# A change to a kernel

A Trainium2 kernel in Tile. Each change is traced through the code before it is run; then its result is given, and at the end why.

## The inputs

From the reference program:

~~~python
D_MODEL = 1024
BATCH = 1
SEQ = 512
DEPTH = 1
HG_HEADS = 8
HG_DK = 128
HG_DV = 128
HG_WIDTH = HG_HEADS * HG_DK
HG_VWIDTH = HG_HEADS * HG_DV
HG_CHUNK = 64
NSA_HEADS = 16
NSA_KV = 4
NSA_GROUP = NSA_HEADS // NSA_KV
NSA_DH = 64
NSA_WIDTH = NSA_HEADS * NSA_DH
NSA_KVW = NSA_KV * NSA_DH
CMP_LEN = 32
CMP_STRIDE = 16
CMP_HIDDEN = 256
SEL_BLOCK = 64
SEL_TOPK = 16
WINDOW = 512
Q_BLOCK = 64
ROPE_THETA = 500000.0
ROPE_DIM = NSA_DH // 4
D_FF = 4 * D_MODEL
PLE_DIM = 256
EPS = 1e-6
NEG = -1e30
IN_SIZES = [HG_WIDTH, HG_WIDTH, HG_VWIDTH, HG_VWIDTH,
            NSA_WIDTH, 6 * NSA_KVW, 3 * NSA_HEADS,
            D_MODEL, D_MODEL]
N_IN = int(sum(IN_SIZES))
SPLIT_POINTS = [int(v) for v in np.cumsum(IN_SIZES)[:-1]]
kernel_name = "hybrid_hgrn2_nsa_sandwich_block"
_drawn_inputs = setup_inputs
def setup_inputs(seed: int = 0) -> dict:
    key = jax.random.key(seed)
    k = jax.random.split(key, 24)
    f32 = jnp.float32
    nrm = lambda kk, shape, sc: jax.random.normal(kk, shape, f32) * sc
    gain = lambda kk, n: 1.0 + 0.05 * jax.random.normal(kk, (DEPTH, n), f32)
    return {
        "x": nrm(k[0], (BATCH, SEQ, D_MODEL), 1.0),
        "p": nrm(k[1], (DEPTH, BATCH, SEQ, PLE_DIM), 1.0),
        "w_in": nrm(k[2], (DEPTH, D_MODEL, N_IN), D_MODEL ** -0.5),
        "w_branch_a": nrm(k[3], (DEPTH, HG_VWIDTH, D_MODEL), HG_VWIDTH ** -0.5),
        "w_branch_b": nrm(k[4], (DEPTH, NSA_WIDTH, D_MODEL), NSA_WIDTH ** -0.5),
        "w_out": nrm(k[5], (DEPTH, D_MODEL, D_MODEL), D_MODEL ** -0.5),
        "norm_pre_mix": gain(k[6], D_MODEL),
        "norm_post_mix": gain(k[7], D_MODEL),
        "norm_pre_mlp": gain(k[8], D_MODEL),
        "norm_post_mlp": gain(k[9], D_MODEL),
        "hg_lb_logits": nrm(k[10], (DEPTH + 1, HG_WIDTH), 0.5),
        "hg_gnorm": gain(k[11], HG_DV),
        "cmp_pe_k": nrm(k[12], (DEPTH, CMP_LEN, NSA_DH), 0.1),
        "cmp_pe_v": nrm(k[13], (DEPTH, CMP_LEN, NSA_DH), 0.1),
        "cmp_wk1": nrm(k[14], (DEPTH, CMP_LEN * NSA_DH, CMP_HIDDEN), (CMP_LEN * NSA_DH) ** -0.5),
        "cmp_wk2": nrm(k[15], (DEPTH, CMP_HIDDEN, NSA_DH), CMP_HIDDEN ** -0.5),
        "cmp_wv1": nrm(k[16], (DEPTH, CMP_LEN * NSA_DH, CMP_HIDDEN), (CMP_LEN * NSA_DH) ** -0.5),
        "cmp_wv2": nrm(k[17], (DEPTH, CMP_HIDDEN, NSA_DH), CMP_HIDDEN ** -0.5),
        "w_up": nrm(k[18], (DEPTH, D_MODEL, D_FF), D_MODEL ** -0.5),
        "w_down": nrm(k[19], (DEPTH, D_FF, D_MODEL), D_FF ** -0.5),
        "w_ple": nrm(k[20], (DEPTH, PLE_DIM, D_MODEL), PLE_DIM ** -0.5),
        "w_ple_gate": nrm(k[21], (DEPTH, D_MODEL, D_MODEL), D_MODEL ** -0.5),
        "norm_ple": gain(k[22], D_MODEL),
    }
def setup_inputs(seed=0):
    import zlib
    import numpy as np
    out = dict(_drawn_inputs(seed))
    spreads = {}
    factors = {'cmp_pe_k': 8.0}
    for name, (base, spread) in spreads.items():
        noise = np.random.default_rng([zlib.crc32(name.encode()), seed]).standard_normal(out[name].shape)
        drawn = base * np.exp(spread * noise) if base else spread * noise
        out[name] = jnp.asarray(drawn.astype(out[name].dtype))
    for name, factor in factors.items():
        out[name] = (out[name] * factor).astype(out[name].dtype)
    return out
~~~

## The kernel

This version passes the check below.

~~~python
from contextlib import ExitStack
import concourse.bass as bass
import concourse.tile as tile
from concourse import mybir
from concourse._compat import with_exitstack
import concourse._compat as _compat
def _warn_once_fixed(msg, *args, **kwargs):
    pass
_compat.warn_once_per_call_stack = _warn_once_fixed
_compat.log.warn_once_per_call_stack = _warn_once_fixed
try:
    import concourse.bass as _b
    _b.log.warn_once_per_call_stack = _warn_once_fixed
except Exception:
    pass
FT = mybir.dt.float32
FR = mybir.dt.float32r
BF = mybir.dt.bfloat16
U8 = mybir.dt.uint8
AF = mybir.ActivationFunctionType
OP = mybir.AluOpType
AX = mybir.AxisListType
PSUM = bass.MemoryType.PSUM
DRAM = bass.MemoryType.DRAM
T = 512
D = 1024
NT = 4
NK = 8
EPS = 1e-6
HG = 8
LEVELS = [1, 2, 4, 8, 16, 32, 64]
C_KC, C_VC, C_KS, C_VS, C_KW, C_VW = (5120 + 256 * i for i in range(6))
C_NQ, C_GATE, C_GA, C_GB = 4096, 6656, 6704, 7728
@with_exitstack
def hybrid_layer(ctx: ExitStack, tc: tile.TileContext, x, p, w_in, w_branch_a, w_branch_b, w_out,
                 norm_pre_mix, norm_post_mix, norm_pre_mlp, norm_post_mlp, hg_lb_logits, hg_gnorm,
                 cmp_pe_k, cmp_pe_v, cmp_wk1, cmp_wk2, cmp_wv1, cmp_wv2, w_up, w_down, w_ple,
                 w_ple_gate, norm_ple, c_ident, c_rope, c_masks, c_causal, c_cmask, out):
    nc = tc.nc
    pe, act, dve, pool, sp = nc.tensor, nc.scalar, nc.vector, nc.gpsimd, nc.sync
    x, p, out = x[0], p[0, 0], out[0]
    w_in, w_branch_a, w_branch_b, w_out = w_in[0], w_branch_a[0], w_branch_b[0], w_out[0]
    w_up, w_down, w_ple, w_ple_gate = w_up[0], w_down[0], w_ple[0], w_ple_gate[0]
    cmp_pe, cmp_w1, cmp_w2 = ((cmp_pe_k[0], cmp_pe_v[0]), (cmp_wk1[0], cmp_wv1[0]),
                              (cmp_wk2[0], cmp_wv2[0]))
    const = ctx.enter_context(tc.tile_pool(name="const", bufs=1))
    wpool = [tc.alloc_tile_pool(name="wts", bufs=3, side="right")]
    scr = ctx.enter_context(tc.tile_pool(name="scr", bufs=1, space=DRAM))
    def row_bcast(ap, n):
        return bass.AP(tensor=ap.tensor, offset=ap.offset, ap=[[0, 128], [1, n]])
    def k_rows(w, r0, nk, c0, n):
        return w[r0:r0 + nk * 128, c0:c0 + n].rearrange("(k p) c -> p k c", p=128)
    ident = const.tile([128, 128], FT, name="ident")
    identr = const.tile([128, 128], FR, name="identr")
    identb = const.tile([128, 128], BF, name="identb")
    half = const.tile([128, 4], FT, name="half")
    dve.memset(half, -0.5)
    def split(hi, lo, src, lo_eng=None):
        act.copy(hi, src)
        (lo_eng or dve).tensor_sub(lo, src, hi)
    rec, marks = [], []
    def mark(m, w=1.0):
        marks.append((m.ins, w + (marks[-1][1] if marks else 0.0)))
    def spread(scale=1.0):
        n = len(rec)
        for i, ins in enumerate(rec):
            pos = i / n * scale * marks[-1][1] if marks else 0
            after = next((a for a, w in marks if w >= pos), None)
            if after is not None and i:
                tc.add_manual_dep(ins, after.name, mybir.DependencyInfo(
                    mybir.DependencyClass.NoSync, mybir.DependencyReason.DATA), reason="spread")
        rec.clear()
        marks.clear()
    def mm3(ps, lh, ll, rh, rl, first, last):
        rec.append(pe.matmul(ps, lh, rh, start=first, stop=False).ins)
        pe.matmul(ps, lh, rl, start=False, stop=False)
        pe.matmul(ps, ll, rh, start=False, stop=last)
    lo_eng = [dve]
    wcount = [0]
    def weights(parts, shape):
        a, b = shape
        wts = wpool[wcount[0] % len(wpool)]
        wcount[0] += 1
        raw = wts.tile([128, 1024], FT, name="raw", tag="raw", bufs=2 if wts is wpool[0] else 1)[:, :a * b].rearrange(
            "p (a b) -> p a b", a=a)
        for src, (p0, p1), (a0, a1), (c0, c1) in parts:
            sp.dma_start(raw[p0:p1, a0:a1, c0:c1], src)
        hi = wts.tile([128, 1024], FR, name="whi", tag="whi")[:, :a * b].rearrange(
            "p (a b) -> p a b", a=a)
        lo = wts.tile([128, 1024], FR, name="wlo", tag="wlo")[:, :a * b].rearrange(
            "p (a b) -> p a b", a=a)
        split(hi, lo, raw, lo_eng[0])
        return hi, lo
    def w_simple(w, r0, nk, c0, n):
        return weights([(k_rows(w, r0, nk, c0, n), (0, 128), (0, nk), (0, n))], (nk, n))
    def job_t(w, c0, mov, psp, m=128):
        hi, lo = w_simple(w, 0, NK, c0, m)
        ps = psp.tile([128, 512], FT, name="ps", tag="main")
        for k in range(NK):
            mm3(ps[:m], hi[:, k], lo[:, k], mov[0][:, k], mov[1][:, k], k == 0, k == NK - 1)
        return ps
    def job_n(chunks, stat, psp, evac):
        for t in range(NT):
            ps = psp.tile([128, 512], FT, name="ps", tag="main")
            for k in range(NK):
                hi, lo = chunks[k // 4]
                s = slice(t * 128, t * 128 + 128)
                pe_first, pe_last = k == 0, k == NK - 1
                o = ps[:, :256]
                rec.append(pe.matmul(o, stat[0][:, k, s], hi[:, k % 4], start=pe_first, stop=False).ins)
                pe.matmul(o, stat[0][:, k, s], lo[:, k % 4], start=False, stop=False)
                pe.matmul(o, stat[1][:, k, s], hi[:, k % 4], start=False, stop=pe_last)
            evac(t, ps[:, :256])
    def n_chunks(w, cols):
        res = []
        for r in range(2):
            parts, c = [], 0
            for c0, n in cols:
                parts.append((k_rows(w, r * 512, 4, c0, n), (0, 128), (0, 4), (c, c + n)))
                c += n
            res.append(weights(parts, (4, c)))
        return res
    def rstd(dst, ss, eps, pool_):
        m = pool_.tile(list(ss.shape), FT, name="ms", tag="ms")
        dve.tensor_scalar(m, ss, 1.0 / D, eps, op0=OP.mult, op1=OP.add)
        pool.tensor_tensor(dst, m, half[:, :ss.shape[1]], op=OP.pow)
    def transpose4(psp, srcs, tag="tr"):
        ps = psp.tile([128, 512], FT, name="tr", tag=tag)
        for i, s in enumerate(srcs):
            pe.transpose(ps[:, i * 128:(i + 1) * 128], s, ident)
        return ps
    ut_pool = tc.alloc_tile_pool(name="ut", reuse_waits="tile", bufs=1)
    uh = ut_pool.tile([128, NK, 512], FR, name="uh")
    ul = ut_pool.tile([128, NK, 512], FR, name="ul")
    mainp = tc.alloc_tile_pool(name="mainp", reuse_waits="tile", bufs=2, space=PSUM)
    with tc.tile_pool(name="pre", reuse_waits="tile", bufs=2) as pre, \
            tc.tile_pool(name="prep", reuse_waits="tile", bufs=2, space=PSUM) as prep:
        xs = [pre.tile([128, D], FT, name="xt", bufs=4) for _ in range(NT)]
        wn = pre.tile([8, 128], FT, name="wn", bufs=1)
        wcol = pre.tile([128, 8], FT, name="wcol", bufs=1)
        sp.dma_start(xs[0], x[0:128])
        sp.dma_start(ident, c_ident)
        sp.dma_start(wn, norm_pre_mix[0].rearrange("(k c) -> k c", c=128))
        first_chunks = n_chunks(w_in, [(C_KS, 128), (C_VS, 128)])
        for t in range(1, NT):
            sp.dma_start(xs[t], x[t * 128:(t + 1) * 128])
        act.copy(identr, ident)
        dve.tensor_copy(identb, ident)
        pw_ = prep.tile([128, 512], FT, name="tr", tag="tr")
        pe.transpose(pw_[:, :8], wn, ident[:8, :8])
        dve.tensor_copy(wcol, pw_[:, :8])
        for t in range(NT):
            sq = pre.tile([128, D], FT, name="sq")
            ss = pre.tile([128, 1], FT, name="ss")
            rs = pre.tile([128, 1], FT, name="rs")
            act.activation(sq, xs[t], AF.Square, accum_out=ss)
            rstd(rs, ss, EPS, pre)
            un = pre.tile([128, D], FT, name="un")
            dve.tensor_scalar(un, xs[t], rs, None, op0=OP.mult)
            for g in range(2):
                ps = transpose4(prep, [un[:, (4 * g + i) * 128:(4 * g + i + 1) * 128] for i in range(4)])
                for i in range(4):
                    k = 4 * g + i
                    src, s = ps[:, i * 128:i * 128 + 128], slice(t * 128, t * 128 + 128)
                    act.activation(uh[:, k, s], src, AF.Copy, scale=wcol[:, k:k + 1])
                    dve.scalar_tensor_tensor(ul[:, k, s], src, wcol[:, k:k + 1], uh[:, k, s].bitcast(FT),
                                             op0=OP.mult, op1=OP.subtract)
    gA_d = scr.tile([8, 128, 512], FT, name="gA_d")
    gB_d = scr.tile([8, 128, 512], FT, name="gB_d")
    yh_d = scr.tile([128, 8, 512], FT, name="yh_d")
    yl_d = scr.tile([128, 8, 512], FT, name="yl_d")
    def gate_tanh(c0, dst, pl, m0, m1):
        for m in range(m0, m1):
            pb = job_t(w_in, c0 + m * 128, (uh, ul), mainp)
            tg = pl.tile([128, 512], FT, name="gt", tag="gt")
            act.activation(tg, pb, AF.Tanh, scale=0.5)
            act.dma_start(dst[m], tg)
    ns_keep = tc.alloc_tile_pool(name="nsk", reuse_waits="tile", bufs=1, side="right")
    bd = ns_keep.tile([128, 4, 64], FT, name="bd")
    pool.memset(bd, 0.0)
    vch = ns_keep.tile([128, 4, 128], FR, name="vch")
    gate = ns_keep.tile([128, NT, 48], FT, name="gate")
    cmask = ns_keep.tile([128, NT, 32], FT, name="cmask")
    sp.dma_start(cmask, c_cmask.rearrange("(t p) n -> p t n", p=128))
    valid = ns_keep.tile([128, NT], FT, name="valid")
    dve.memset(valid, 1.0)
    dve.tensor_scalar(valid[:, 0:1], cmask[:, 0, 0:1], 0.0, None, op0=OP.is_equal)
    rope = ns_keep.tile([128, NT, 32], FT, name="rope")
    sp.dma_start(rope, c_rope.rearrange("(t p) n -> p t n", p=128))
    causal = ns_keep.tile([128, 128], BF, name="causal")
    cf = ns_keep.tile([128, 128], FT, name="cf")
    sp.dma_start(cf, c_causal)
    dve.tensor_copy(causal, cf)
    cp = tc.alloc_tile_pool(name="cp", reuse_waits="tile", bufs=1)
    prp = tc.alloc_tile_pool(name="prp", reuse_waits="tile", bufs=2, space=PSUM)
    def main_ps():
        return mainp.tile([128, 512], FT, name="ps", tag="main")
    def cmp_ps():
        return prp.tile([128, 512], FT, name="cps", tag="cp")
    pets = []
    for b in range(2):
        pet = cp.tile([128, 16], FT, name=f"pet{b}")
        pen = cp.tile([16, 128], FT, name="pen")
        sp.dma_start(pen, cmp_pe[b].rearrange("(j two) d -> j (two d)", two=2))
        pp = cmp_ps()
        pe.transpose(pp[:, :16], pen, ident[:16, :16])
        act.copy(pet, pp[:, :16])
        pets.append(pet)
    def cmp_load(b):
        kcd = [cp.tile([128, 512], FT, name=f"kcd{g}", bufs=2) for g in range(4)]
        for gp in range(2):
            ps = job_t(w_in, (C_KC, C_VC)[b] + gp * 128, (uh, ul), mainp)
            for j in range(2):
                src = ps[j * 64:j * 64 + 64]
                act.copy(kcd[2 * gp + j][0:64], src)
                dve.tensor_copy(kcd[2 * gp + j][64:128, 0:511], src[:, 1:512])
        return kcd
    def cmp_core(b, kcd):
        pet = pets[b]
        ph = cmp_ps()
        for a in range(2):
            xh = cp.tile([128, 8, 4, 32], FR, name="xh", bufs=2)
            xl = cp.tile([128, 8, 4, 32], FR, name="xl", bufs=2)
            for g in range(4):
                xf = cp.tile([128, 8, 32], FT, name="xf", bufs=2)
                pool.memset(xf[:, :, 31:32], 0.0)
                kv = kcd[g].rearrange("p (n j two) -> p j n two", j=8, two=2)
                dve.tensor_add(xf[:, :, 0:31], kv[:, :, a:a + 31, 0],
                               pet[:, 8 * a:8 * a + 8, None].to_broadcast([128, 8, 31]))
                split(xh[:, :, g], xl[:, :, g], xf)
            for c in range(2):
                hi, lo = w_simple(cmp_w1[b], (2 * a + c) * 512, 4, 0, 256)
                for k in range(4):
                    J = 4 * c + k
                    mm3(ph[:, :256], xh[:, J].rearrange("p g n -> p (g n)"),
                        xl[:, J].rearrange("p g n -> p (g n)"), hi[:, k], lo[:, k],
                        a == 0 and J == 0, a == 1 and J == 7)
        return ph
    def cmp_out(b, ph):
        hx = cp.tile([128, 256], FT, name="hx")
        act.copy(hx, ph[:, :256])
        ht = cp.tile([128, 256], FT, name="ht")
        act.activation(ht, hx, AF.Square)
        dve.tensor_scalar(ht, ht, 0.044715, 1.0, op0=OP.mult, op1=OP.add)
        dve.tensor_mul(ht, ht, hx)
        act.activation(ht, ht, AF.Tanh, scale=0.7978845608028654)
        dve.scalar_tensor_tensor(ht, ht, 1.0, hx, op0=OP.add, op1=OP.mult)
        pt = cmp_ps()
        for i in range(2):
            pe.transpose(pt[:, i * 128:i * 128 + 128], ht[:, i * 128:i * 128 + 128], ident)
        hT = cp.tile([128, 2, 128], FT, name="hT")
        act.copy(hT, pt[:, :256].rearrange("p (a b) -> p a b", a=2))
        w2 = cp.tile([128, 2, 128], FT, name="w2")
        for i in range(2):
            sp.dma_start(w2[:, :, i * 64:i * 64 + 64],
                         cmp_w2[b].rearrange("(k p) c -> p k c", p=128))
        po = cmp_ps()
        if b == 0:
            for i in range(2):
                pe.matmul(po[:, :128], w2[:, i], hT[:, i], start=(i == 0), stop=(i == 1))
            pov = po[:, :128].rearrange("p (g n) -> p g n", g=4)
            for j in range(2):
                act.activation(bd[j * 64:j * 64 + 64, :, j * 32:j * 32 + 32],
                               pov[j * 64:j * 64 + 64], AF.Copy, scale=0.5)
        else:
            for g in range(4):
                for i in range(2):
                    pe.matmul(po[:32, g * 64:g * 64 + 64], hT[:, i, g * 32:g * 32 + 32],
                              w2[:, i, 0:64], start=(i == 0), stop=(i == 1))
            vc = cp.tile([32, 4, 64], FT, name="vc")
            act.activation(vc, po[:32, :256].rearrange("p (g d) -> p g d", g=4), AF.Copy, scale=0.5)
            for r in range(0, 128, 32):
                act.copy(vch[r:r + 32, :, 0:64], vc)
                dve.tensor_sub(vch[r:r + 32, :, 64:128], vc, vch[0:32, :, 0:64])
    def gate_job():
        pg = job_t(w_in, C_GATE, (uh, ul), mainp, m=48)
        gt = cp.tile([48, 512], FT, name="gt")
        act.activation(gt, pg[:48], AF.Tanh, scale=0.5)
        pp = cmp_ps()
        for t in range(NT):
            pe.transpose(pp[:, t * 48:t * 48 + 48], gt[:, t * 128:t * 128 + 128], ident[:48, :48])
        dve.tensor_scalar(gate, pp[:, :192].rearrange("p (t n) -> p t n", t=4), 1.0, None, op0=OP.add)
        dve.tensor_mul(gate[:, :, 0:16], gate[:, :, 0:16],
                       valid[:, :, None].to_broadcast([128, 4, 16]))
    ns = tc.alloc_tile_pool(name="ns", reuse_waits="tile", bufs=2, side="right")
    def rope_apply(xn, t, H):
        c = rope[:, t, None, 0:16].to_broadcast([128, H, 16])
        s1 = rope[:, t, None, 16:24].to_broadcast([128, H, 8])
        s2 = rope[:, t, None, 24:32].to_broadcast([128, H, 8])
        a = ns.tile([128, H, 16], FT, name="ra", tag=f"ra{H}")
        b = ns.tile([128, H, 16], FT, name="rb", tag=f"rb{H}")
        pool.tensor_mul(a, xn[:, :, 0:16], c)
        pool.tensor_mul(b[:, :, 0:8], xn[:, :, 8:16], s1)
        pool.tensor_mul(b[:, :, 8:16], xn[:, :, 0:8], s2)
        pool.tensor_add(a, a, b)
        return a
    trp = [prp, "tr"]
    def tr_r(srcs):
        ps = trp[0].tile([128, 512], FR, name="trr", tag=trp[1])
        for i, s in enumerate(srcs):
            pe.transpose(ps[:, i * 128:(i + 1) * 128], s, identr)
        return ps
    def kv_job(pr, ck, cv, kdst, vdst, chunks=None):
        KH, KL, V = [], [], vdst
        st = ns.tile([128, 2, NT, 2, 128], FR, name="stage", bufs=1)
        hn, ln = st[:, 0], st[:, 1]
        def evac(t, ps):
            kn = ns.tile([128, 2, 64], FT, name="knat")
            act.copy(kn, ps[:, 0:128].rearrange("p (g d) -> p g d", g=2))
            ra = rope_apply(kn, t, 2)
            dve.tensor_copy(kn[:, :, 0:16], ra)
            k2 = kn[:, :, None, :].to_broadcast([128, 2, 2, 64])
            h2 = hn[:, t].rearrange("p g (a d) -> p g a d", a=2)
            act.copy(h2, k2)
            dve.tensor_sub(ln[:, t].rearrange("p g (a d) -> p g a d", a=2), k2, h2)
            for j in range(2):
                s = ps[:, 128 + j * 64:192 + j * 64]
                split(V[j][:, t, 0:64], V[j][:, t, 64:128], s)
        job_n(chunks or n_chunks(w_in, [(ck + pr * 128, 128), (cv + pr * 128, 128)]),
              (uh, ul), mainp, evac)
        for j in range(2):
            for src, dst, e in ((hn, KH, 0), (ln, KL, 1)):
                ps = tr_r([src[:, t, j] for t in range(NT)])
                kt = kdst[2 * j + e]
                if e:
                    act.copy(kt, ps.bitcast(FT))
                else:
                    dve.tensor_copy(kt, ps)
                dst.append(kt)
        return KH, KL, V
    def q_job(g):
        return q_rest(*q_main(g))
    def q_main(g):
        qsn = ns.tile([128, NT, 4, 128], FR, name="stage", bufs=1)
        qn = ns.tile([128, NT, 256], FT, name="qn", bufs=1)
        def evac(t, ps):
            act.activation(qn[:, t], ps, AF.Copy, scale=0.125)
            q4 = qn[:, t].rearrange("p (h d) -> p h d", h=4)
            ra = rope_apply(q4, t, 4)
            act.copy(qsn[:, t, :, 0:16], ra)
            act.copy(qsn[:, t, :, 16:64], q4[:, :, 16:64])
            dve.tensor_sub(qsn[:, t, :, 64:80], ra, qsn[:, t, :, 0:16])
            dve.tensor_sub(qsn[:, t, :, 80:128], q4[:, :, 16:64], qsn[:, t, :, 16:64])
        job_n(n_chunks(w_in, [(C_NQ + g * 256, 256)]), (uh, ul), mainp, evac)
        return qsn, qn
    def q_rest(qsn, qn):
        qs = [ns.tile([128, 512], FR, name="qs", tag="qs", bufs=8) for _ in range(4)]
        for h in range(4):
            ps = tr_r([qsn[:, t, h] for t in range(NT)])
            if h % 2:
                act.copy(qs[h], ps.bitcast(FT))
            else:
                dve.tensor_copy(qs[h], ps)
        qt = []
        for i in range(2):
            ps = trp[0].tile([128, 512], FT, name="trq", tag=trp[1])
            for t in range(NT):
                pe.transpose(ps[:, t * 128:t * 128 + 128], qn[:, t, i * 128:i * 128 + 128], ident)
            qq = ns.tile([128, 512], FT, name="qt", bufs=2)
            act.copy(qq, ps)
            qt.append(qq)
        return qs, qt
    def cmp_soft(g, qt):
        pc = trp[0].tile([128, 512], FT, name="pc", tag=trp[1])
        for t in range(NT):
            for i in range(2):
                o = t * 128 + i * 64
                pe.matmul(pc[:, o:o + 64], qt[i][:, t * 128:t * 128 + 128], bd[:, g],
                          start=True, stop=True)
        sc = ns.tile([128, NT, 4, 32], FT, name="sc")
        dve.tensor_add(sc, pc.rearrange("p (t h n) -> p t h n", t=4, h=4),
                       cmask[:, :, None, :].to_broadcast([128, NT, 4, 32]))
        s3 = sc.rearrange("p t h n -> p (t h) n")
        mx = ns.tile([128, 16], FT, name="cmx")
        dve.tensor_reduce(mx, s3, axis=AX.X, op=OP.max)
        dve.tensor_sub(s3, s3, mx[:, :, None].to_broadcast([128, 16, 32]))
        act.activation(s3, s3, AF.Exp)
        sm = ns.tile([128, 16], FT, name="csm")
        dve.tensor_reduce(sm, s3, axis=AX.X, op=OP.add)
        rc = ns.tile([128, 16], FT, name="crc")
        dve.reciprocal(rc, sm)
        dve.tensor_mul(rc.rearrange("p (t h) -> p t h", t=4), rc.rearrange("p (t h) -> p t h", t=4),
                       gate[:, :, 4 * g:4 * g + 4])
        pool.tensor_mul(s3, s3, rc[:, :, None].to_broadcast([128, 16, 32]))
        return sc
    def cmp_probs(sc):
        chl = []
        for t in range(NT):
            pct = trp[0].tile([128, 512], FT, name="pct", tag=trp[1])
            for h in range(4):
                pe.transpose(pct[:32, h * 128:h * 128 + 128], sc[:, t, h], ident)
            if t % 2 == 0:
                chl.append(ns.tile([128, 512], FR, name="chl", bufs=4))
            o, c = t % 2 * 64, chl[-1]
            act.copy(c[o:o + 32], pct[:32])
            dve.tensor_sub(c[o + 32:o + 64], pct[:32], c[o:o + 32])
        return chl
    def attend(g, qs, chl, kvs):
        P2, j = divmod(g, 2)
        def scores(t, br):
            KH, KL, V = kvs[br]
            q, nk = slice(t * 128, t * 128 + 128), (t + 1) * 128
            Ps, sums = [], at.tile([128, 4], FT, name="sums", bufs=4)
            for h in range(4):
                ps = nsp.tile([128, 512], FT, name="ps_s", tag="sc")
                pe.matmul(ps[:, :nk], qs[h][:, q], KH[j][:, :nk], start=True, stop=False)
                pe.matmul(ps[:, :nk], qs[h][:, q], KL[j][:, :nk], start=False, stop=False)
                mark(pe.matmul(ps[:, nk - 128:nk], identb, causal, start=False, stop=True), nk / 512)
                nm = at.tile([128, 1], FT, name="nm", bufs=6)
                dve.tensor_reduce(nm, ps[:, :nk], axis=AX.X, op=OP.max, negate=True)
                pt = at.tile([128, 512], FT, name="P", bufs=8)
                act.activation(pt[:, :nk], ps[:, :nk], AF.Exp, bias=nm, accum_out=sums[:, h:h + 1])
                Ps.append(pt)
            r = at.tile([128, 4], FT, name="r", bufs=4)
            dve.reciprocal(r, sums)
            gi = 16 * (br + 1) + 4 * g
            dve.tensor_mul(r, r, gate[:, t, gi:gi + 4])
            for h in range(4):
                if h < 3:
                    dve.tensor_scalar(Ps[h][:, :nk], Ps[h][:, :nk], r[:, h:h + 1], None, op0=OP.mult)
                else:
                    act.activation(Ps[h][:, :nk], Ps[h][:, :nk], AF.Copy, scale=r[:, h:h + 1])
            return Ps
        def values(t, br, Ps, py):
            V = kvs[br][2]
            for kt in range(t + 1):
                ps = transpose4(nsp, [Ps[h][:, kt * 128:kt * 128 + 128] for h in range(4)])
                hi = at.tile([128, 512], FR, name="pth")
                lo = at.tile([128, 512], FR, name="ptl")
                split(hi, lo, ps)
                pe.matmul(py, V[j][:, kt], hi, start=(br == 0 and kt == 0), stop=False)
                mark(pe.matmul(py, V[j][:, kt], lo, start=False, stop=False), 1.0)
        def store(t, py):
            q = slice(t * 128, t * 128 + 128)
            a, b = slice(j * 64, j * 64 + 64), slice(64 - j * 64, 128 - j * 64)
            tmp = at.tile([128, 512], FT, name="ytmp", bufs=1)
            act.activation(tmp[a], py[b], AF.Copy, scale=0.5)
            dve.scalar_tensor_tensor(tmp[a], py[a], 0.5, tmp[a], op0=OP.mult, op1=OP.add)
            yh = at.tile([128, 512], FR, name="yh", bufs=1)
            yl = at.tile([128, 512], FR, name="yl", bufs=1)
            act.copy(yh[a], tmp[a])
            pool.tensor_sub(yl[a], tmp[a], yh[a])
            for e, d, o in ((act, yh_d, yh), (pool, yl_d, yl)):
                e.dma_start(d[a, 4 * P2:4 * P2 + 4, q],
                            o.bitcast(FT)[a].rearrange("p (h t) -> p h t", h=4))
        steps = [(t, br) for t in range(NT) for br in range(2)]
        pend = scores(*steps[0])
        yield True
        for i, (t, br) in enumerate(steps):
            nxt = scores(*steps[i + 1]) if i + 1 < len(steps) else None
            if br == 0:
                py = nsp.tile([128, 512], FT, name="py", tag="py")
            values(t, br, pend, py)
            pend = nxt
            if br:
                o = t % 2 * 64
                pe.matmul(py, vch[o:o + 64, g], chl[t // 2][o:o + 64], start=False, stop=True)
                store(t, py)
            yield True
    def together(*gens):
        live = list(gens)
        while live:
            live = [g for g in live if next(g, None) is not None]
    def ks_tiles():
        return [[ns.tile([128, 512], FR, name="kt", bufs=8) for _ in range(4)] for _ in range(2)]
    def kv_tiles(pl):
        return ([[pl.tile([128, 512], FR, name="kt", bufs=8) for _ in range(4)] for _ in range(2)],
                [[pl.tile([128, 4, 128], FR, name="V", bufs=4) for _ in range(2)] for _ in range(2)])
    kv_dst = [kv_tiles(ns)]
    def kv(pr, br, chunks=None):
        return kv_job(pr, (C_KS, C_KW)[br], (C_VS, C_VW)[br], kv_dst[pr][0][br], kv_dst[pr][1][br], chunks)
    gp = tc.alloc_tile_pool(name="gp", reuse_waits="tile", bufs=2)
    k0 = kv(0, 0, first_chunks)
    kcd = cmp_load(0)
    vcd = cmp_load(1)
    k1 = kv(0, 1)
    ph = cmp_core(0, kcd)
    gate_job()
    q0, qt0 = q_job(0)
    cmp_out(0, ph)
    ph = cmp_core(1, vcd)
    gate_tanh(C_GB, gB_d, gp, 0, 1)
    sc0 = cmp_soft(0, qt0)
    q1, qt1 = q_job(1)
    gate_tanh(C_GB, gB_d, gp, 1, 2)
    cmp_out(1, ph)
    c0 = cmp_probs(sc0)
    sc1 = cmp_soft(1, qt1)
    gate_tanh(C_GB, gB_d, gp, 2, 3)
    c1 = cmp_probs(sc1)
    gate_tanh(C_GB, gB_d, gp, 3, 4)
    gp.release()
    cp.release()
    prp.release()
    kv2 = tc.alloc_tile_pool(name="kv2", reuse_waits="tile", bufs=1)
    kv_dst.append(kv_tiles(kv2))
    trp[:] = [mainp, "main"]
    nsp = tc.alloc_tile_pool(name="nsp", reuse_waits="tile", bufs=2, space=PSUM)
    at = gp = tc.alloc_tile_pool(name="at", reuse_waits="tile", bufs=2, side="right")
    lo_eng[0] = pool
    rec.clear()
    def advance(a, na, b=None, nb=0):
        for i in range(max(na, nb)):
            if i < na:
                next(a, None)
            if i < nb:
                next(b, None)
    a0 = attend(0, q0, c0, (k0, k1))
    advance(a0, 6)
    kb = kv(1, 0)
    gate_tanh(C_GB, gB_d, gp, 4, 5)
    spread(1)
    a1 = attend(1, q1, c1, (k0, k1))
    advance(a0, 4, a1, 6)
    kb = kb, kv(1, 1)
    gate_tanh(C_GB, gB_d, gp, 5, 6)
    q2 = q_main(2)
    spread(1)
    q2, qt2 = q_rest(*q2)
    c2 = cmp_probs(cmp_soft(2, qt2))
    a2 = attend(2, q2, c2, kb)
    advance(a1, 4, a2, 6)
    gate_tanh(C_GB, gB_d, gp, 6, 7)
    gate_tanh(C_GB, gB_d, gp, 7, 8)
    q3 = q_main(3)
    spread(1)
    q3, qt3 = q_rest(*q3)
    c3 = cmp_probs(cmp_soft(3, qt3))
    a3 = attend(3, q3, c3, kb)
    advance(a2, 4, a3, 6)
    gate_tanh(C_GA, gA_d, gp, 0, 1)
    gate_tanh(C_GA, gA_d, gp, 1, 2)
    spread(1)
    advance(a3, 4)
    gate_tanh(C_GA, gA_d, gp, 2, 3)
    gate_tanh(C_GA, gA_d, gp, 3, 4)
    spread(1)
    lo_eng[0] = dve
    kv2.release()
    at.release()
    nsp.release()
    ns.release()
    ns_keep.release()
    yt_pool = tc.alloc_tile_pool(name="yt", reuse_waits="tile", bufs=1, side="right")
    yah = yt_pool.tile([128, 8, 512], FR, name="yah")
    yal = yt_pool.tile([128, 8, 512], FR, name="yal")
    hg = tc.alloc_tile_pool(name="hg", reuse_waits="tile", bufs=2)
    hgp = tc.alloc_tile_pool(name="hgp", reuse_waits="tile", bufs=3, space=PSUM)
    lbl = hg.tile([16, 128], FT, name="lbl", bufs=1)
    sp.dma_start(lbl, hg_lb_logits.rearrange("l (h c) -> (l h) c", c=128))
    lbp = hgp.tile([128, 512], FT, name="lbp", tag="misc")
    pe.transpose(lbp[:, :16], lbl, ident[:16, :16])
    lbt = hg.tile([128, 16], FT, name="lbt", bufs=1)
    dve.tensor_copy(lbt, lbp[:, :16])
    lbd = hg.tile([128, 8], FT, name="lbd", bufs=1)
    dve.tensor_sub(lbd, lbt[:, 0:8], lbt[:, 8:16])
    act.activation(lbd, lbd, AF.Tanh, scale=0.5)
    lba = hg.tile([128, 8], FT, name="lba", bufs=1)
    lbb = hg.tile([128, 8], FT, name="lbb", bufs=1)
    lbn = hg.tile([128, 8], FT, name="lbn", bufs=1)
    dve.tensor_scalar(lba, lbd, -0.25, 0.25, op0=OP.mult, op1=OP.add)
    dve.tensor_scalar(lbb, lbd, 0.25, 0.75, op0=OP.mult, op1=OP.add)
    dve.tensor_scalar(lbn, lba, -1.0, None, op0=OP.mult)
    masks = hg.tile([128, 448], U8, name="masks", bufs=1)
    maskf = wpool[0].tile([128, 1024], FT, name="raw", tag="raw", bufs=2)[:, :448]
    sp.dma_start(maskf, c_masks)
    dve.tensor_copy(masks, maskf)
    gnr = hg.tile([128, 128], FT, name="gnr", bufs=1)
    sp.dma_start(gnr, row_bcast(hg_gnorm, 128))
    dve.tensor_scalar(gnr, gnr, 0.5, None, op0=OP.mult)
    ATs = []
    for i in range(2):
        at = hg.tile([128, 4, 128], FT, name=f"at{i}", bufs=1)
        pool.memset(at, 0.0)
        ATs.append(at)
    def hgrn_main(pr):
        v = hg.tile([128, NT, 256], FT, name="v")
        job_n(n_chunks(w_in, [(2048 + pr * 256, 256)]), (uh, ul), mainp,
              lambda t, ps: act.copy(v[:, t], ps))
        g2 = hg.tile([128, NT, 256], FT, name="g2")
        def evac_g(t, ps):
            tg = hg.tile([128, 256], FT, name="tg")
            act.activation(tg, ps, AF.Tanh, scale=0.5)
            dve.scalar_tensor_tensor(tg, tg, 1.0, ps, op0=OP.add, op1=OP.mult)
            pool.tensor_mul(g2[:, t].rearrange("p (j c) -> p j c", j=2),
                            tg.rearrange("p (j c) -> p j c", j=2),
                            gnr[:, None, :].to_broadcast([128, 2, 128]))
        job_n(n_chunks(w_in, [(3072 + pr * 256, 256)]), (uh, ul), mainp, evac_g)
        heads = []
        for j in range(2):
            h = 2 * pr + j
            pf = job_t(w_in, 1024 + h * 128, (uh, ul), mainp)
            th = hg.tile([128, 512], FT, name="th")
            act.activation(th, pf, AF.Tanh, scale=0.5)
            f = hg.tile([128, 512], FT, name="f", bufs=4)
            dve.tensor_scalar(f, th, lba[:, h:h + 1], lbb[:, h:h + 1], op0=OP.mult, op1=OP.add)
            ks = hg.tile([128, 512], FT, name="ks", bufs=4)
            dve.tensor_scalar(ks, th, lbn[:, h:h + 1], lba[:, h:h + 1], op0=OP.mult, op1=OP.add)
            pq = job_t(w_in, h * 128, (uh, ul), mainp)
            tq = hg.tile([128, 512], FT, name="tq")
            act.activation(tq, pq, AF.Tanh, scale=0.5)
            q0 = hg.tile([128, 512], FT, name="q0", bufs=4)
            dve.scalar_tensor_tensor(q0, tq, 1.0, pq, op0=OP.add, op1=OP.mult)
            qp = hg.tile([128, 512], FT, name="qp", bufs=4)
            pool.tensor_mul(qp, q0, f)
            heads.append((f, ks, q0, qp))
        return heads, v, g2
    def hgrn_head(h, f, ks, q0, qp, v, g2):
        j = h % 2
        at = ATs[j]
        def second(ap, b):
            return ap.rearrange("p (n two b) -> p n two b", two=2, b=b)[:, :, 1, :]
        def level(l):
            b = LEVELS[l]
            ps = hgp.tile([128, 4, 64], FT, name="lev", tag="lev", bufs=3)
            for c in range(4):
                s = slice(c * 128, c * 128 + 128)
                pe.matmul(ps[:, c].rearrange("p (n b) -> p n b", b=b), ks[:, s], second(qp[:, s], b),
                          start=True, stop=True)
            return ps
        def place(l, ps):
            b = LEVELS[l]
            if b >= 32:
                for s0 in range(0, 128, 2 * b):
                    act.copy(at[s0:s0 + b, :, s0 + b:s0 + 2 * b],
                             ps[s0:s0 + b, :, s0 // 2:s0 // 2 + b])
                return
            dst = at.rearrange("p c (n two b) -> p c n two b", two=2, b=b)[:, :, :, 1, :]
            m = masks[:, 128 + 64 * l:192 + 64 * l].rearrange("p (n b) -> p n b", b=b)
            dve.copy_predicated(dst, m[:, None].to_broadcast([128, 4, 64 // b, b]),
                                ps.rearrange("p c (n b) -> p c n b", b=b))
        pd = hgp.tile([128, 4, 128], FT, name="lev0", tag="lev", bufs=3)
        for c in range(4):
            pe.matmul(pd[:, c], ks[:, c * 128:c * 128 + 128], q0[:, c * 128:c * 128 + 128],
                      start=True, stop=True)
        dve.copy_predicated(at, masks[:, None, 0:128].to_broadcast([128, 4, 128]), pd)
        p0 = None
        tot = f
        for l, b in enumerate(LEVELS):
            p1 = level(l)
            nb = 512 // (2 * b)
            tv = tot.rearrange("p (n two) -> p n two", two=2)
            qv = qp.rearrange("p (n two b) -> p n two b", two=2, b=b)[:, :, 1, :]
            kv = ks.rearrange("p (n two b) -> p n two b", two=2, b=b)[:, :, 0, :]
            dve.tensor_mul(qv, qv, tv[:, :, 0:1].to_broadcast([128, nb, b]))
            pool.tensor_mul(kv, kv, tv[:, :, 1:2].to_broadcast([128, nb, b]))
            nt_ = hg.tile([128, nb], FT, name=f"tot{b}")
            dve.tensor_mul(nt_, tv[:, :, 0], tv[:, :, 1])
            tot = nt_
            if l:
                place(l - 1, p0)
            p0 = p1
            yield True
        place(len(LEVELS) - 1, p0)
        pk = hgp.tile([128, 512], FT, name="pk", tag="misc")
        for c in range(3):
            pe.transpose(pk[:, c * 128:c * 128 + 128], ks[:, c * 128:c * 128 + 128], ident)
        yield True
        kn = hg.tile([128, 384], FT, name="kn")
        act.copy(kn, pk[:, :384])
        vj = v[:, :, j * 128:(j + 1) * 128]
        pu = hgp.tile([128, 512], FT, name="pu", tag="misc")
        for c in range(3):
            pe.matmul(pu[:, c * 128:c * 128 + 128], kn[:, c * 128:c * 128 + 128], vj[:, c],
                      start=True, stop=True)
        yield True
        S = hg.tile([128, 3, 128], FT, name="S")
        act.copy(S[:, 0], pu[:, 0:128])
        for c in range(1, 3):
            dve.scalar_tensor_tensor(S[:, c], S[:, c - 1], tot[:, c:c + 1],
                                     pu[:, c * 128:c * 128 + 128], op0=OP.mult, op1=OP.add)
        po = hgp.tile([128, 512], FT, name="po", tag="misc")
        for c in range(4):
            s = slice(c * 128, c * 128 + 128)
            pe.matmul(po[:, s], at[:, c], vj[:, c], start=True, stop=(c == 0))
            if c:
                pe.matmul(po[:, s], qp[:, s], S[:, c - 1], start=False, stop=True)
        yield True
        sq = hg.tile([128, 512], FT, name="hsq")
        act.activation(sq, po, AF.Square)
        ss = hg.tile([128, 4], FT, name="ss")
        dve.tensor_reduce(ss, sq.rearrange("p (c d) -> p c d", c=4), axis=AX.X, op=OP.add)
        ms = hg.tile([128, 4], FT, name="hms")
        dve.tensor_scalar(ms, ss, 1.0 / 128, EPS * 512.0, op0=OP.mult, op1=OP.add)
        rs = hg.tile([128, 4], FT, name="hrs")
        pool.tensor_tensor(rs, ms, half, op=OP.pow)
        yield True
        gr = hg.tile([128, 4, 128], FT, name="gr")
        pool.tensor_mul(gr, g2[:, :, j * 128:(j + 1) * 128],
                        rs[:, :, None].to_broadcast([128, 4, 128]))
        y = hg.tile([128, 4, 128], FT, name="y")
        dve.tensor_mul(y, po.rearrange("p (c d) -> p c d", c=4), gr)
        yield True
        py = transpose4(hgp, [y[:, c] for c in range(4)], tag="misc")
        split(yah[:, h], yal[:, h], py)
    for pr in range(4):
        heads, v, g2 = hgrn_main(pr)
        live = [hgrn_head(2 * pr + j, *heads[j], v, g2) for j in range(2)]
        while live:
            live = [g for g in live if next(g, None) is not None]
    gate_tanh(C_GA, gA_d, hg, 4, 8)
    hgp.release()
    hg.release()
    ut_pool.release()
    yb_pool = ctx.enter_context(tc.tile_pool(name="yb", reuse_waits="tile", bufs=1))
    hpool = ctx.enter_context(tc.tile_pool(name="hp", reuse_waits="tile", bufs=1))
    h1 = hpool.tile([128, NT, D], FT, name="h1")
    facc = hpool.tile([128, NT, D], FT, name="facc")
    wpool.append(tc.alloc_tile_pool(name="wtx", reuse_waits="tile", bufs=3))
    mg = tc.alloc_tile_pool(name="mg", reuse_waits="tile", bufs=1)
    mgh = mg.tile([128, 8, 512], FR, name="mgh")
    mgl = mg.tile([128, 8, 512], FR, name="mgl")
    ybh = yb_pool.tile([128, 8, 512], FR, name="ybh", tag="yh")
    ybl = yb_pool.tile([128, 8, 512], FR, name="ybl", tag="yl")
    for k in range(8):
        sp.dma_start(ybh[:, k].bitcast(FT), yh_d[:, k])
        sp.dma_start(ybl[:, k].bitcast(FT), yl_d[:, k])
    wb = w_branch_b.rearrange("(a j k p) c -> j p a k c", a=2, j=2, p=64)
    with tc.tile_pool(name="mm", reuse_waits="tile", bufs=2, side="right") as mm:
        for m in range(8):
            ta = mm.tile([128, 512], FT, name="ta")
            pool.dma_start(ta, gA_d[m])
            tb = mm.tile([128, 512], FT, name="tb")
            pool.dma_start(tb, gB_d[m])
            hi, lo = weights([(wb[j, :, a, :, m * 128:(m + 1) * 128], (j * 64, j * 64 + 64),
                               (4 * a, 4 * a + 4), (0, 128)) for j in range(2) for a in range(2)],
                             (8, 128))
            pb = mainp.tile([128, 512], FT, name="ps", tag="main")
            for k in range(NK):
                mm3(pb, hi[:, k], lo[:, k], ybh[:, k], ybl[:, k], k == 0, k == NK - 1)
            dve.scalar_tensor_tensor(tb, tb, 1.0, pb, op0=OP.add, op1=OP.mult)
            pa = job_t(w_branch_a, m * 128, (yah, yal), mainp)
            dve.scalar_tensor_tensor(ta, ta, 1.0, pa, op0=OP.add, op1=OP.mult)
            dve.tensor_add(tb, tb, ta)
            split(mgh[:, m], mgl[:, m], tb)
    mainp.release()
    yt_pool.release()
    tp = ctx.enter_context(tc.tile_pool(name="tp", reuse_waits="tile", bufs=2, space=PSUM))
    vh = yb_pool.tile([128, NK, 512], FR, name="vh", tag="yh")
    vl = yb_pool.tile([128, NK, 512], FR, name="vl", tag="yl")
    def row(pool_, w, name):
        r = pool_.tile([128, D], FT, name=name, bufs=1)
        pool.dma_start(r, row_bcast(w, D))
        return r
    def to_t(src, t, hi, lo):
        for g in range(2):
            ps = transpose4(tp, [src[:, (4 * g + i) * 128:(4 * g + i + 1) * 128] for i in range(4)])
            s = (slice(None), slice(4 * g, 4 * g + 4), slice(t * 128, t * 128 + 128))
            split(hi[s], lo[s], ps.rearrange("p (k t) -> p k t", k=4))
    def proj_n(w, stat, nk, evac):
        for c in range(2):
            ch = [w_simple(w, kk * 128, 2, c * 512, 512) for kk in range(0, nk, 2)]
            for t in range(NT):
                ps = tp.tile([128, 512], FT, name="acc", tag="acc", bufs=3)
                s = slice(t * 128, t * 128 + 128)
                for k in range(nk):
                    hi, lo = ch[k // 2]
                    pe.matmul(ps, stat[0][:, k, s], hi[:, k % 2], start=(k == 0), stop=False)
                    pe.matmul(ps, stat[0][:, k, s], lo[:, k % 2], start=False, stop=False)
                    pe.matmul(ps, stat[1][:, k, s], hi[:, k % 2], start=False, stop=(k == nk - 1))
                evac(c, t, ps)
    def halves(ap):
        return [ap[:, 0:512], ap[:, 512:1024]]
    def sumsq(pl, src, dst):
        sq = pl.tile([128, 512], FT, name="sqs", bufs=1)
        act.activation(sq, src, AF.Square, accum_out=dst)
    def rms(pl, ss, eps):
        a = pl.tile([128, 1], FT, name="rsa")
        b = pl.tile([128, 1], FT, name="rsb")
        r = pl.tile([128, 1], FT, name="rsr")
        dve.tensor_scalar(a, ss[:, 0:1], 1.0 / D, eps, op0=OP.mult, op1=OP.add)
        dve.scalar_tensor_tensor(b, ss[:, 1:2], 1.0 / D, a, op0=OP.mult, op1=OP.add)
        pool.tensor_tensor(r, b, half[:, 0:1], op=OP.pow)
        return r
    def residual(pl, zws, ss, eps, base, dst):
        r = rms(pl, ss, eps)
        for z, b, d in zip(zws, halves(base), halves(dst)):
            dve.scalar_tensor_tensor(d, z, r, b, op0=OP.mult, op1=OP.add)
    with tc.tile_pool(name="wo", reuse_waits="tile", bufs=2, side="right") as wo:
        w_post = row(wo, norm_post_mix, "w_post")
        w_pre = row(wo, norm_pre_mlp, "w_pre")
        sss = [wo.tile([128, 2], FT, name="ssz", bufs=4) for _ in range(NT)]
        def evac_o(c, t, ps):
            sumsq(wo, ps, sss[t][:, c:c + 1])
            zw = halves(facc[:, t])[c]
            dve.tensor_mul(zw, ps, halves(w_post)[c])
            if c == 0:
                return
            xt = wo.tile([128, D], FT, name="xt")
            pool.dma_start(xt, x[t * 128:(t + 1) * 128])
            residual(wo, halves(facc[:, t]), sss[t], 4 * EPS, xt, h1[:, t])
            s2 = wo.tile([128, 2], FT, name="ssh")
            for i, hh in enumerate(halves(h1[:, t])):
                sumsq(wo, hh, s2[:, i:i + 1])
            r = rms(wo, s2, EPS)
            vn = wo.tile([128, D], FT, name="vn")
            for hh, w, d in zip(halves(h1[:, t]), halves(w_pre), halves(vn)):
                dve.scalar_tensor_tensor(d, hh, r, w, op0=OP.mult, op1=OP.mult)
            to_t(vn, t, vh, vl)
        proj_n(w_out, (mgh, mgl), NK, evac_o)
    mg.release()
    pn = wpool[0].tile([128, 1024], FT, name="raw", tag="raw", bufs=2).rearrange(
        "p (t c) -> p t c", t=NT)
    sp.dma_start(pn, p.rearrange("(t q) c -> q t c", q=128))
    pq = tc.alloc_tile_pool(name="pq", reuse_waits="tile", bufs=1)
    pth = pq.tile([128, 2, 512], FR, name="pth")
    ptl = pq.tile([128, 2, 512], FR, name="ptl")
    for i in range(2):
        ps = transpose4(tp, [pn[:, t, i * 128:(i + 1) * 128] for t in range(NT)])
        split(pth[:, i], ptl[:, i], ps)
    with tc.tile_pool(name="ff", reuse_waits="tile", bufs=2, side="right") as ff:
        fhl = [[ff.tile([128, NK, 512], FR, name=f"f{e}{i}", bufs=1) for e in "hl"] for i in range(2)]
        ssf = [pq.tile([128, 2], FT, name=f"ssf{t}") for t in range(NT)]
        def up_mm(ps, wt, n0, n1):
            for k in range(NK):
                mm3(ps[:, n0:n1], wt[0][:, k], wt[1][:, k], vh[:, k, n0:n1], vl[:, k, n0:n1],
                    k == 0, k == NK - 1)
        for qd in range(4):
            fh, fl = fhl[qd % 2]
            def up_evac(m, ps):
                r = ff.tile([128, 512], FT, name="r")
                act.activation(r, ps, AF.Relu)
                act.activation(r, r, AF.Square)
                split(fh[:, m], fl[:, m], r)
            early = 4 if qd == 0 else 0
            held = []
            for m in range(early):
                wt = w_simple(w_up, 0, NK, (qd * 8 + m) * 128, 128)
                ps = tp.tile([128, 512], FT, name="up", tag="up", bufs=3)
                up_mm(ps, wt, 0, 256)
                held.append((wt, ps))
                if len(held) == 3:
                    w_, p_ = held.pop(0)
                    up_mm(p_, w_, 256, 512)
                    up_evac(m - 2, p_)
            for i, (wt, ps) in enumerate(held):
                up_mm(ps, wt, 256, 512)
                up_evac(early - len(held) + i, ps)
            for m in range(early, 8):
                wt = w_simple(w_up, 0, NK, (qd * 8 + m) * 128, 128)
                ps = tp.tile([128, 512], FT, name="up", tag="up", bufs=3)
                up_mm(ps, wt, 0, 512)
                up_evac(m, ps)
            def evac_d(c, t, ps, qd=qd):
                d = facc[:, t, c * 512:c * 512 + 512]
                if qd == 0:
                    act.copy(d, ps)
                else:
                    dve.tensor_add(d, ps, d)
                if qd == 3:
                    sumsq(ff, d, ssf[t][:, c:c + 1])
                    dve.tensor_mul(d, d, halves(w_post2)[c])
            if qd < 3:
                proj_n(w_down[qd * 1024:(qd + 1) * 1024], (fh, fl), NK, evac_d)
        w_post2 = row(pq, norm_post_mlp, "w_post2")
        def evac_d3(c, t, ps):
            evac_d(c, t, ps)
            if c == 1:
                residual(ff, halves(facc[:, t]), ssf[t], EPS, h1[:, t], h1[:, t])
                to_t(h1[:, t], t, vh2, vl2)
        vh2 = yb_pool.tile([128, NK, 512], FR, name="vh2", tag="yh")
        vl2 = yb_pool.tile([128, NK, 512], FR, name="vl2", tag="yl")
        proj_n(w_down[3072:4096], (fh, fl), NK, evac_d3)
    with tc.tile_pool(name="pl", reuse_waits="tile", bufs=2, side="right") as pl:
        pw = pl.tile([128, NT, D], FT, name="pw", bufs=1)
        w_pl = row(pl, norm_ple, "w_pl")
        proj_n(w_ple, (pth, ptl), 2,
               lambda c, t, ps: act.copy(pw[:, t, c * 512:c * 512 + 512], ps))
        sse = [pl.tile([128, 2], FT, name="sse", bufs=4) for _ in range(NT)]
        def evac_e(c, t, ps):
            tg = pl.tile([128, 512], FT, name="tg")
            act.activation(tg, ps, AF.Tanh, scale=0.5)
            d = pw[:, t, c * 512:c * 512 + 512]
            dve.scalar_tensor_tensor(d, tg, 1.0, d, op0=OP.add, op1=OP.mult)
            sumsq(pl, d, sse[t][:, c:c + 1])
            dve.tensor_mul(d, d, halves(w_pl)[c])
            if c == 1:
                o = pl.tile([128, D], FT, name="o")
                residual(pl, halves(pw[:, t]), sse[t], 4 * EPS, h1[:, t], o)
                for i in range(2):
                    sp.dma_start(out[t * 128:(t + 1) * 128, i * 512:i * 512 + 512],
                                 o[:, i * 512:i * 512 + 512])
        proj_n(w_ple_gate, (vh2, vl2), NK, evac_e)
    pq.release()
    wpool[1].release()
    wpool[0].release()
_INS = ['x', 'p', 'w_in', 'w_branch_a', 'w_branch_b', 'w_out', 'norm_pre_mix', 'norm_post_mix',
        'norm_pre_mlp', 'norm_post_mlp', 'hg_lb_logits', 'hg_gnorm', 'cmp_pe_k', 'cmp_pe_v',
        'cmp_wk1', 'cmp_wk2', 'cmp_wv1', 'cmp_wv2', 'w_up', 'w_down', 'w_ple', 'w_ple_gate',
        'norm_ple']
def _constants():
    import numpy as np
    ident = np.eye(128, dtype=np.float32)
    inv = np.asarray(500000.0 ** (-np.arange(8) * 2.0 / 16), np.float32)
    ang = np.arange(T, dtype=np.float32)[:, None] * inv[None, :]
    c, s = np.cos(ang), np.sin(ang)
    rope = np.concatenate([c, c, -s, s], axis=1).astype(np.float32)
    i = np.arange(128)
    masks = [i[:, None] == i[None, :]]
    for b in LEVELS[:5]:
        t = i[i // b % 2 == 1]
        masks.append((i[:, None] // (2 * b) == t[None, :] // (2 * b)) & (i[:, None] // b % 2 == 0))
    masks = np.concatenate(masks, axis=1).astype(np.float32)
    causal = np.where(i[None, :] <= i[:, None], 0.0, -1e30).astype(np.float32)
    n = np.arange(32)
    cmask = np.where((n[None, :] * 16 + 31 <= np.arange(T)[:, None]) & (n[None, :] < 31),
                     0.0, -1e30).astype(np.float32)
    cmask[:, 31] = -2e30
    return {'c_ident': ident, 'c_rope': rope, 'c_masks': masks, 'c_causal': causal, 'c_cmask': cmask}
def kernel(**inputs):
    import numpy as _np
    import concourse.bacc as _bacc
    import concourse.tile as _tile
    from concourse import mybir as _mybir
    from concourse.bass_utils import run_bass_kernel_spmd as _run
    nc = _bacc.Bacc("TRN2", target_bir_lowering=False, num_devices=1)
    arrays, args = {}, []
    for name, a in [(n, inputs[n]) for n in _INS] + list(_constants().items()):
        a = _np.ascontiguousarray(a)
        arrays[f"in_{name}_dram"] = a
        args.append(nc.dram_tensor(f"in_{name}_dram", a.shape, _mybir.dt.from_np(a.dtype), kind="ExternalInput").ap())
    args.append(nc.dram_tensor("out_0_dram", (1, T, D), _mybir.dt.float32, kind="ExternalOutput").ap())
    with _tile.TileContext(nc, schedule_with_timeline_sim=True) as tc:
        hybrid_layer(tc, *args)
    r = _run(nc, [arrays], core_ids=[0])
    return r.results[0]["out_0_dram"]
~~~

## The check

Each version is built for the chip and then run in the instruction-level simulator with its race detector on. The run must end, and the outputs must be finite and agree with the reference within bounds. A version can fail by a data race, a semaphore race, a deadlock, NaN or inf, wrong values, a read of memory that it has not written, or a refusal by the build. The simulator fills memory that was never written with NaN and refuses most reads of bytes that still belong to an earlier tile. Tile gives a tile its slot at its first write; tiles of one tag take their slots in the order in which the code first writes them, while other ready work may be reordered; a deadlock over slots is found when the kernel is built.

## Change 1, to the kernel above

~~~diff
--- before.py
+++ after.py
@@ -481,14 +481,10 @@
     ph = cmp_core(1, vcd)
     gate_tanh(C_GB, gB_d, gp, 0, 1)
     sc0 = cmp_soft(0, qt0)
-    q1, qt1 = q_job(1)
     gate_tanh(C_GB, gB_d, gp, 1, 2)
     cmp_out(1, ph)
     c0 = cmp_probs(sc0)
-    sc1 = cmp_soft(1, qt1)
     gate_tanh(C_GB, gB_d, gp, 2, 3)
-    c1 = cmp_probs(sc1)
-    gate_tanh(C_GB, gB_d, gp, 3, 4)
     gp.release()
     cp.release()
     prp.release()
@@ -507,33 +503,36 @@
                 next(b, None)
     a0 = attend(0, q0, c0, (k0, k1))
     advance(a0, 6)
-    kb = kv(1, 0)
-    gate_tanh(C_GB, gB_d, gp, 4, 5)
+    q1 = q_main(1)
+    gate_tanh(C_GB, gB_d, gp, 3, 4)
     spread(1)
+    q1, qt1 = q_rest(*q1)
+    c1 = cmp_probs(cmp_soft(1, qt1))
     a1 = attend(1, q1, c1, (k0, k1))
     advance(a0, 4, a1, 6)
+    kb = kv(1, 0)
     kb = kb, kv(1, 1)
-    gate_tanh(C_GB, gB_d, gp, 5, 6)
+    gate_tanh(C_GB, gB_d, gp, 4, 5)
     q2 = q_main(2)
     spread(1)
     q2, qt2 = q_rest(*q2)
     c2 = cmp_probs(cmp_soft(2, qt2))
     a2 = attend(2, q2, c2, kb)
     advance(a1, 4, a2, 6)
+    gate_tanh(C_GB, gB_d, gp, 5, 6)
     gate_tanh(C_GB, gB_d, gp, 6, 7)
-    gate_tanh(C_GB, gB_d, gp, 7, 8)
     q3 = q_main(3)
     spread(1)
     q3, qt3 = q_rest(*q3)
     c3 = cmp_probs(cmp_soft(3, qt3))
     a3 = attend(3, q3, c3, kb)
     advance(a2, 4, a3, 6)
+    gate_tanh(C_GB, gB_d, gp, 7, 8)
     gate_tanh(C_GA, gA_d, gp, 0, 1)
-    gate_tanh(C_GA, gA_d, gp, 1, 2)
     spread(1)
     advance(a3, 4)
+    gate_tanh(C_GA, gA_d, gp, 1, 2)
     gate_tanh(C_GA, gA_d, gp, 2, 3)
-    gate_tanh(C_GA, gA_d, gp, 3, 4)
     spread(1)
     lo_eng[0] = dve
     kv2.release()
@@ -698,7 +697,7 @@
         live = [hgrn_head(2 * pr + j, *heads[j], v, g2) for j in range(2)]
         while live:
             live = [g for g in live if next(g, None) is not None]
-    gate_tanh(C_GA, gA_d, hg, 4, 8)
+    gate_tanh(C_GA, gA_d, hg, 3, 8)
     hgp.release()
     hg.release()
     ut_pool.release()
~~~

### Trace

1. The diff, in its order.
 - Hunk 1 removes `q_job(1)`, `cmp_soft(1, qt1)`, `cmp_probs(sc1)` and gate GB 3 from the stretch before `cp.release()`. Tags: `stage`, `qn`, `qs`, `qt`, `sc`, `chl` in `ns`; PSUM `main` and `tr`; `gt` in `gp`.
 - Hunk 2a puts `q_main(1)`, GB 3, `spread(1)`, `q_rest(*q1)` and `cmp_probs(cmp_soft(1, qt1))` after `advance(a0, 6)`, with `trp` now `[mainp, "main"]`.
 - Hunk 2b moves `kv(1, 0)` behind `advance(a0, 4, a1, 6)`. Tags: `stage`, `knat`, `kt`/`V` of `kv2`.
 - Hunk 2c shifts gates: GB 4, then 5 and 6, then 7 with GA 0, then GA 1 and 2.
 - Hunk 3 starts the last `gate_tanh` at 3.

2. Is every gate slice written exactly once? GB: 0, 1, 2 early; 3 beside q1; 4 beside kv/q2; 5, 6; 7. That gives 0..7. GA: 0, then 1 and 2, then `gate_tanh(C_GA, gA_d, hg, 3, 8)` gives 3..7. All eight slices of both DRAM tiles are written before the `mm` loop reads `gA_d[m]` and `gB_d[m]`. The last call still precedes `hg.release()`, `ut_pool.release()` and `mainp.release()`, so `uh`, `ul` and `mainp` live.

3. Names. `q1 = q_main(1)` is the pair (qsn, qn); `q_rest(*q1)` unpacks it and returns (qs, qt). `attend(1, q1, c1, (k0, k1))` follows both. `kb = kv(1, 0)`, then `kb = kb, kv(1, 1)`, makes the pair; its first reader is `attend(2, ...)`. Does `a1` need `kb`? It takes `(k0, k1)`, so no.

4. `stage`, bufs=1. Writers in order: k0, k1, q0, q1, kv(1,0), kv(1,1), q2, q3. q1's tile is read last by `tr_r` in `q_rest`, before kv(1,0) writes its own. Both kinds are 8192 bytes per partition: 2·4·2·128·4 and 4·4·128·4. `qn` is likewise read out in `q_rest(1)` before `q_main(2)`.

5. `qs`, bufs=8: q0 takes 0-3, q1 takes 4-7, q2 takes 0-3 again. Is a0 finished by then? The generator yields 1 + 8 = 9 times; `advance(a0, 6)` plus 4 is 10 calls, so all its reads precede `q_rest(2)`. For q3, a1 gets 6 + 4 = 10 calls first. `chl`, bufs=4, two tiles per group: c2 reuses c0's pair after a0 ended, c3 c1's after a1 ended. `qt`, bufs=2: qt1's tiles follow `cmp_soft(0, qt0)`, the reader of qt0.

6. PSUM. `nsp` has tags sc, tr, py at 2 banks each, 6 in all; `mainp` adds 2, 8 in all. Can `main` jam under q1's transposes? Each `trr`, `trq`, `pc` or `pct` tile is written and copied out without holding a second one through its life. With two slots the third tile needs only the first tile's copy, which is earlier code.

7. Early stretch. `ph` of `cmp_core(1)` holds a `cp` slot through `cmp_soft(0)`, which uses `tr`. `cmp_out(1)` reads `ph` into `hx`; `pt` takes the second slot, `po` reuses `ph`'s. `vch` is filled there, before a0. `bd` and `gate` came earlier still, from `cmp_out(0)` and `gate_job`, so moved `cmp_soft(1)` reads written bytes.

8. Could `spread` make a cycle? Added edges run from marks of `advance(a0, 6)` to `rec` matmuls of `q_main(1)` and GB 3, all later in code. `rec.clear()` precedes that advance. The next spread has marks from a0 and a1 and `rec` from kv(1,0), kv(1,1), GB 4, q_main(2), again later. a1's marks need q1 and c1, whose `main` slots wait on copies of older jobs. Each edge points backward, both ends on PE, where MATMULs start and complete in program order according to the Trainium skill's TensorE page; data waits remain Tile's.

9. Engines. `lo_eng[0] = pool` now does q1's weight low parts: `tensor_sub` of SBUF tiles, no PSUM operand. kv's V split passes no `lo_eng`, so dve reads the PSUM source. `q_main` evacuates by act, and the rope's pool ops read `qn` in SBUF.

10. Space. All `ns` tags of q1 were already declared by q0, sc0 and c0 with the same shapes and bufs, before `at` is stacked on that side. `gt` is still declared in `gp`, `at` and `hg`. `kv2` holds the same tiles as before; nothing grows.

11. Weights. `n_chunks` for kv and q holds 2 of 3 `whi`/`wlo` slots and each job's chunks are spent before the third later request needs one. The final `spread(1)` clears `rec` with marks from `advance(a3, 4)`.

12. No fault was found. The riskiest new access is q1's transposes through `main` amid a0; copies after each tile and the backward edges of `spread` close it. The forecast is a pass.

Verdict before the run: it passes the check (chance of passing: 91 in 100).

### Result

The version passed the check.

## Why change 1 passed

A near version deadlocked:

~~~text
DeadlockException: Deadlock detected!
Tile stage_2072 (needed by I-2121, InstTensorCopy from kernel.py::314) is waiting for a slot of tag 'stage' (without tag= or offset=, a tile's tag is its name) of pool 'ns' (bufs=1); all of that tag's slots are held by stage_1914.
Tile knat_2192 (needed by I-2193, InstTensorCopy from kernel.py::309) is waiting for a slot of tag 'knat' (without tag= or offset=, a tile's tag is its name) of pool 'ns' (bufs=2); all of that tag's slots are held by knat_2112, knat_2152.
[cut]
~~~

From that version to this one:

~~~diff
--- before.py
+++ after.py
@@ -505,5 +505,4 @@
     advance(a0, 6)
     q1 = q_main(1)
-    kb = kv(1, 0)
     gate_tanh(C_GB, gB_d, gp, 3, 4)
     spread(1)
@@ -512,4 +511,5 @@
     a1 = attend(1, q1, c1, (k0, k1))
     advance(a0, 4, a1, 6)
+    kb = kv(1, 0)
     kb = kb, kv(1, 1)
     gate_tanh(C_GB, gB_d, gp, 4, 5)
~~~

The place most likely to break is tag `stage` of pool `ns`, with one slot. `q_main(1)` fills a `stage` tile whose last readers are the `tr_r` transposes in `q_rest(*q1)`. `kv_job` also writes a `stage` tile. In the passing version `kb = kv(1, 0)` stands after `q1, qt1 = q_rest(*q1)` and after `advance(a0, 4, a1, 6)`, so the first tile's readers come earlier in code and free the slot.

The near version called `kv(1, 0)` between `q_main(1)` and `q_rest(*q1)`. Its message says stage_2072 waits on stage_1914, and knat_2192 waits while knat_2112 and knat_2152 hold both `knat` slots. The stage copies `act.copy(h2, k2)` read `kn`, so two trips fill `knat` and the third trip's copy into `kn` cannot start.

The closing of the cycle is likely, since the message is cut. The `ps` tiles of the third and fourth trips (`t` = 2 and 3) then keep both `main` slots. `trp[:] = [mainp, "main"]` sends the transposes of `q_rest` to that same tag, behind them and behind kv's own transposes. So the readers that would free stage_1914 get no bank.

The deciding rule is that tiles of one tag take slots in the code's order of first writes; it is stated in the check, and the message shows the block.

The trace in hindsight. The forecast was right. Step 4 decided it: it lists the writers of `stage` in order and places q1's last read before kv(1,0)'s write. Step 6 adds that `main` does not jam under the transposes. Recounted: both `stage` kinds are 8192 bytes, `attend` yields 9 times against 10 calls, and PSUM use is 8 banks. The pass settles the build's doubts on space, the slot order and the added edges of `spread`. Step 12 named the transposes through `main` as the riskiest access and left out the one-slot `stage` tile, which step 4 had closed. Behaviour on a chip is not run.

To carry over. When a producer is split from its last reader, as `q_main` from `q_rest`, check that no call placed between them writes another tile of the same one-slot tag, and that the reader's PSUM tag is not queued behind that call.
